# A change to a kernel

A Trainium2 kernel in Tile. Each change is traced through the code before it is run; then its result is given, and at the end why.

## The inputs

From the reference program:

~~~python
D_MODEL = 2048
BATCH = 1
SEQ = 512
DEPTH = 1
N_META = 16
SB_HEADS = 8
SB_HEAD_DIM = D_MODEL // 16
SB_WIDTH = SB_HEADS * SB_HEAD_DIM
POOL_WINDOWS = (2, 4, 8, 16)
POOL_GROUPS = len(POOL_WINDOWS)
POOL_WIDTH = D_MODEL // 2
POOL_GROUP_DIM = POOL_WIDTH // POOL_GROUPS
Q_BLOCK = 128
RMS_EPS = 1e-6
IN_SIZES = (SB_WIDTH, SB_WIDTH, SB_WIDTH, SB_WIDTH, POOL_WIDTH, POOL_WIDTH, D_MODEL, D_MODEL)
IN_COLS = sum(IN_SIZES)
DEPTH_2 = 2
MIX_WIDTH = D_MODEL
EPS = 1e-6
BLOCK = 128
NEG = -1e30
SWA_WIDTH = MIX_WIDTH // 2
SWA_HEAD_DIM = 64
SWA_Q_HEADS = SWA_WIDTH // SWA_HEAD_DIM
SWA_KV_HEADS = 2
SWA_GROUP = SWA_Q_HEADS // SWA_KV_HEADS
WINDOW = 128
MLA_WIDTH = MIX_WIDTH - SWA_WIDTH
MLA_V_DIM = 128
MLA_HEADS = MLA_WIDTH // MLA_V_DIM
MLA_NOPE_DIM = 128
MLA_ROPE_DIM = 64
MLA_QK_DIM = MLA_NOPE_DIM + MLA_ROPE_DIM
Q_LORA_RANK = 384
KV_LORA_RANK = 256
ROPE_THETA = 10000.0
A_Q = SWA_Q_HEADS * SWA_HEAD_DIM
A_KV = SWA_KV_HEADS * SWA_HEAD_DIM
A_GATE = SWA_WIDTH
def setup_inputs(seed=0):
    out = dict(first_inputs(seed))
    for name, value in second_inputs(seed + 1).items():
        if name != "x":
            out[name + "_2"] = value
    return out
def setup_inputs(seed=0):
    import zlib
    import numpy as np
    out = dict(_drawn_inputs(seed))
    spreads = {}
    factors = {'meta_tokens': 2.995,
     'norm_gain': 5.166,
     'attn_norm_g_2': 7.321,
     'swa_sinks_2': 29.784,
     'q_a_norm_g_2': 8.0,
     'kv_a_norm_g_2': 8.0,
     'final_norm_g_2': 8.096}
    for name, (base, spread) in spreads.items():
        noise = np.random.default_rng([zlib.crc32(name.encode()), seed]).standard_normal(out[name].shape)
        drawn = base * np.exp(spread * noise) if base else spread * noise
        out[name] = __import__('jax').numpy.asarray(drawn.astype(out[name].dtype))
    for name, factor in factors.items():
        out[name] = (out[name] * factor).astype(out[name].dtype)
    return out
~~~

## The kernel

This version passes the check below. Parts that the changes do not touch are left out, as marked.

~~~python
import numpy as np
import concourse.bass as bass
import concourse.tile as tile
from concourse import mybir
F32 = mybir.dt.float32
F32R = mybir.dt.float32r
AF = mybir.ActivationFunctionType
ALU = mybir.AluOpType
AX = mybir.AxisListType
PSUM = bass.MemoryType.PSUM
DRAM = bass.MemoryType.DRAM
P = 128
D = 2048
KT = D // P
S = 512
META = 16
NT = S + META
# ... lines 18 to 31 stand in the diff
ZN = [128, 128, 128, 128, 16]
def mmcost(n):
    return max(108.0, 216.0 * n / 512)
class Unit:
# ... lines 36 to 41 stand in the diff
        self.clock = 0.0
        self.gens = []
        self.side_live = 0
        self.hold = None
        self.held = []
    def U(self, name, dt=F32):
        return self.up.tile([P, UW], dt, tag="u", name=name)
    def UR(self, name):
        return self.U(name, F32R)
    def small(self, name):
        return self.smp.tile([P, 4], F32, tag="sm", name=name)
    def bank(self, name):
        return self.pp.tile([P, 512], F32, tag="b", name=name)
# ... lines 55 to 57 left out
    def done(self, n=1):
        self.side_live -= n
    def start(self, gen, ready=0.0):
        g = [gen, self.clock + ready, 0, False]
        self.gens.append(g)
        return g
    def advance(self, g):
        try:
            cost, delay, need = next(g[0])
# ... lines 67 to 78 left out
    def need(self, *gs):
        for g in gs:
            while not g[3]:
                if self.side_live + g[2] > SIDE_BANKS:
                    others = [x for x in self.gens if x is not g]
                    self.advance(others[0])
# ... lines 85 to 93 stand in the diff
                    self.clock += cost
                    self.poll()
            else:
# ... lines 97 to 142 stand in the diff
        mm(out, ah, bh, start=start, stop=False, skip_group_check=skip)
        mm(out, ah, bl, start=False, stop=False, skip_group_check=skip)
        mm(out, al, bh, start=False, stop=stop, skip_group_check=skip)
    def low(self, l, src, h, eng=None):
        (eng or self.nc.vector).tensor_tensor(l, src, h.bitcast(F32), ALU.subtract)
    def split(self, h, l, src, eng=None):
        self.nc.scalar.copy(h, src)
        self.low(l, src, h, eng)
    def gemm(self, chunk, kts, rhs, outs, first, last, off=0, m=P, stride=None):
        st = stride or m
        wh, wl = chunk
        for n, kt in enumerate(kts):
            sl = slice(off + n * st, off + n * st + m)
            xh, xl = rhs[kt]
            a, z = first and n == 0, last and n == len(kts) - 1
            mm = self.nc.tensor.matmul
            for w, x, s, e in ((wh, xh, a, False), (wh, xl, False, False), (wl, xh, False, z)):
                for ps, lo, hi in outs:
                    mm(ps, w[:, sl], x[:, lo:hi], start=s, stop=e)
            if n % 2 == 1 or n == len(kts) - 1:
                yield (2 if n % 2 else 1) * 3 * sum(mmcost(hi - lo) for _, lo, hi in outs)
# ... lines 164 to 176 left out
    def unit(self, src, rhs, evac, ntok=S, lo=0, kts=None, pre=None):
        nk = src.shape[-1] // P
        kts = kts or list(range(nk))
        chunks = [src[:, c:min(c + CH, nk * P)] for c in range(0, nk * P, CH)]
        def body():
# ... lines 182 to 186 left out
            else:
                h = ntok // 2
                b = [self.bank("pm"), self.bank("pm2")]
                outs = [(b[0][:, :h], lo, lo + h), (b[1][:, :h], lo + h, lo + ntok)]
            for c in range(len(chunks)):
                w = self.chunk()
# ... lines 193 to 206 stand in the diff
    def rsqrt(self, ms, out, n, cost=0):
        nc = self.nc
        y = self.U("rsy")
        t = self.U("rst")
        nc.scalar.activation(y[:, :n], ms[:, :n], AF.Ln)
        nc.scalar.activation(y[:, :n], y[:, :n], AF.Exp, scale=-0.5)
# ... lines 213 to 226 left out
    def rms_gen(self, acc, n, nfeat, out, delay=8000, fast=False):
        ones = None
        if not fast:
            yield 0, delay, 0
            acc, ones = self.halves(acc, n), self.trir[:, P:]
            delay = 2500
        yield 0, delay, 2
        ms = self.U("ms")
# ... lines 235 to 239 left out
    def halves(self, acc, n):
        h, l = self.UR("ach"), self.UR("acl")
        self.split(h[:, :n], l[:, :n], acc[:, :n])
        return [h, l]
# ... lines 244 to 248 left out
    def sigmoid_of(self, p, n=S):
        nc = self.nc
        e = self.U("sg")
        nc.vector.tensor_scalar(e[:, :n], p, -80.0, None, ALU.max)
        nc.scalar.activation(e[:, :n], e[:, :n], AF.Exp, scale=-1.0)
        nc.scalar.activation(e[:, :n], e[:, :n], AF.Ln, bias=1.0)
        nc.scalar.activation(e[:, :n], e[:, :n], AF.Exp, scale=-1.0)
        return e
    def build(self):
        nc, tc, i = self.nc, self.tc, self.i
        with tc.tile_pool(name="cst", bufs=1) as cp, tc.tile_pool(name="wp", bufs=1, reuse_waits="tile") as self.wp, \
                tc.tile_pool(name="up", bufs=U_BUFS, reuse_waits="tile") as self.up, \
                tc.tile_pool(name="smp", bufs=16, reuse_waits="tile") as self.smp, \
                tc.tile_pool(name="pp", bufs=8, space=PSUM, reuse_waits="tile") as self.pp, \
                tc.tile_pool(name="dp", bufs=1, space=DRAM) as self.dp, tc.manual_schedule():
            nc.scalar.preload_act_table_set("natural_log_exp_and_others")
            self.vec = cp.tile([P, V_END], F32, name="vec")
# ... lines 266 to 273 stand in the diff
            self.rsb = cp.tile([P, NT], F32, name="rsb")
            self.rsq = cp.tile([P, S], F32, name="rsq")
# ... lines 276 to 281 stand in the diff
                self.layer(plan, l)
            self.run(plan)
    def vcol(self, base, n):
# ... lines 285 to 315 stand in the diff
                for kt in range(KT):
                    sq = self.U("sq")
                    nc.scalar.activation(sq, xts[kt], AF.Square)
                    a, e = acc[kt % 2], (nc.gpsimd, nc.vector)[kt % 2]
                    if kt < 2:
                        e.tensor_copy(a, sq)
                    else:
# ... lines 323 to 336 stand in the diff
            def f(b):
                p, gs = self.U("p"), self.U("gs")
                nc.vector.tensor_tensor(p[:, :S], b, self.rsb[:, META:], ALU.mult)
                e = self.sigmoid_of(p[:, :S])
                nc.gpsimd.tensor_tensor(gs[:, :S], p[:, :S], e[:, :S], ALU.mult)
                d[key] = gs
            return f
        def ev_q(d):
            def f(b):
                q, h, l = self.U("q"), self.UR("qh"), self.UR("ql")
                nc.vector.tensor_tensor(q[:, :S], b, self.rsq, ALU.mult)
                self.split(h[:, :S], l[:, :S], q[:, :S])
                d["q"] = (h, l)
# ... lines 350 to 355 stand in the diff
            return t
        def ev_k(d):
            def f(b):
# ... lines 359 to 404 stand in the diff
                u = full(b, "uf")
                g = t // 2
                w = 2 << g
                cur, k = u, 1
                while k < w:
# ... lines 410 to 422 left out
        def mix(g):
            chunks = [i["w_pl"][g]]
            def body():
                w = self.chunk()
                self.need(ug.pop(2 * g), ug.pop(2 * g + 1))
                rhs = [us.pop(2 * g), us.pop(2 * g + 1)]
                for e in range(2):
                    b = self.bank("pm")
                    yield from self.gemm(w, [0, 1], rhs, [(b, 0, S)], True, True, off=e * P, stride=2 * P)
                    t = 2 * g + e
                    o, h, l = self.U("opf"), self.UR("oph"), self.UR("opl")
                    nc.vector.scalar_tensor_tensor(o[:, :S], b, self.vcol(V_PS, t), gps.pop(t)[:, :S], ALU.mult, ALU.mult)
# ... lines 435 to 480 stand in the diff
                if n == 0:
                    self.op.clear()
                    acc[0], acc[1] = self.U("acc1"), self.U("acc2")
                xr, hs, fg = xres.pop(n), self.U("hs"), self.U("fgx")
                nc.vector.tensor_tensor(hs[:, :S], b, xr[:, :S], ALU.add)
                nc.scalar.activation(fg[:, :S], hs[:, :S], AF.Copy, scale=self.vcol(V_FG, n))
                nc.sync.dma_start(self.xs[0][n], fg[:, :S])
                h, l = self.UR("xh"), self.UR("xl")
                g = self.vcol(V_G0, n)
                nc.scalar.activation(h[:, :S], fg[:, :S], AF.Copy, scale=g)
                nc.vector.scalar_tensor_tensor(l[:, :S], fg[:, :S], g, h[:, :S].bitcast(F32), ALU.mult, ALU.subtract)
# ... lines 492 to 499 left out
            def f():
                xres[n] = self.U("xr")
                nc.sync.dma_start(xres[n][:, :S], i["xT"][n][:, META:])
# ... lines 503 to 514 left out
        ms, m2, r2 = self.U("ms"), self.U("m2"), self.U("r2")
# ... lines 516 to 529 left out
    def stick(self, d):
        nc = self.nc
        mm = nc.tensor.matmul
# ... lines 533 to 575 left out
        def halves(b):
            s = spf[b]
            sp[b] = place(0, b)
            self.split(sp[b][0], sp[b][1], s, nc.gpsimd if b < 2 else None)
            if b == 4:
                cum[4] = sp[4]
            elif b:
                n2 = ZN[b + 1]
                nc.gpsimd.tensor_tensor(s[:n2, P:], s[:n2, P:], spf.pop(b + 1), ALU.add)
            return 0
# ... lines 586 to 613 left out
        for ops, need in (
            (((Z, 4), (Z, 3)), 1),
            (((soft, 4), (soft, 3), (Z, 2)), 1),
            (((halves, 4), (halves, 3), (soft, 2), (Z, 1)), 0),
            (((later, 3), (halves, 2), (soft, 1)), 0),
            (((later, 2), (halves, 1), (W, 4), (W, 3)), 1),
# ... lines 620 to 633 left out
        rest[0].clear()
        rest[2].clear()
        o = self.side_bank("o")
        c = 0
        for n, (x, y) in enumerate(((0, 0), (0, 1), (1, 0))):
            for b in range(5):
# ... lines 640 to 649 stand in the diff
        nc, i = self.nc, self.i
        X = self.X
        w2 = i["w_in_2"][l]
        st = {}
        def rs_ready():
            if self.norm is not None:
                self.need(self.norm)
# ... lines 657 to 663 left out
        def ev_ka(b):
            t = scaled(b, "kf")
            st["K"] = []
            for kv in range(2):
                hh, ll = self.UR("khh"), self.UR("kll")
                src = t[64 * kv:64 * kv + 64, :S]
# ... lines 670 to 677 left out
        def va_gen(t):
# ... lines 679 to 684 left out
            for kv in range(2):
                h = self.UR("vh")
                h3 = h[:, :S].rearrange("p (a c) -> p a c", a=4)
                src = p3[:, :, 64 * kv:64 * kv + 64]
# ... lines 689 to 693 left out
        def stack(t):
            sa, sb = self.UR("sa"), self.UR("sb")
# ... lines 696 to 701 left out
        self.ya = ya = []
        def ev_qa(n):
            def f(b):
                qs[n] = stack(scaled(b, "qf", self.rsq))
            return f
        def gate(b):
            p, gs = scaled(b, "p"), self.U("gs")
            e = self.sigmoid_of(p[:, :S])
            nc.gpsimd.tensor_tensor(gs[:, :S], p[:, :S], e[:, :S], ALU.mult)
            return gs
        def ev_ga(n):
            def f(b):
# ... lines 714 to 720 stand in the diff
        cf = {"q": [], "k": []}
        cn = {"q": [], "k": []}
        accs = {}
        def ev_c(key, n, last):
            def f(b):
                t = scaled(b, "cf")
                if n == 0:
                    accs[key] = self.U("cacc")
                sq = self.U("sq")
                nc.scalar.activation(sq[:, :S], t[:, :S], AF.Square)
                self.addto(accs[key], sq, S, n == 0)
                cf[key].append(t)
                if last:
                    st["g" + key] = self.start(norm_c(key))
            return f
        def norm_c(key):
# ... lines 737 to 741 left out
            base = V_QA + 3 * l if key == "q" else V_KV + 2 * l
            for n in range(nf):
                t = cf[key][n]
                h, lo = self.UR("cnh"), self.UR("cnl")
                nc.vector.scalar_tensor_tensor(t[:, :S], t[:, :S], self.vcol(base, n), rc[:, :S], ALU.mult, ALU.mult)
                self.split(h[:, :S], lo[:, :S], t[:, :S])
                cn[key].append((h, lo))
            cf[key].clear()
            yield 0, 0, 0
# ... lines 751 to 760 stand in the diff
            use(t1)
        def kr_unit():
            src = i["w_kr"][l]
            chunks = [(src[:, :512],), (src[:, 512:],)]
            def body():
                b = self.bank("pm")
                for c in range(2):
                    w = self.chunk()[0]
                    for n in range(8):
                        for p in range(2):
                            mm = nc.tensor.matmul
# ... lines 772 to 778 left out
                def use(r):
                    h, lo = self.UR("krh"), self.UR("krl")
                    nc.scalar.copy(h[:64, :S], r[:64, :S])
                    nc.scalar.copy(h[64:, :S], r[:64, :S])
                    self.low(lo[:64, :S], r[:64, :S], h[:64, :S])
                    self.low(lo[64:, :S], r[:64, :S], h[:64, :S])
# ... lines 785 to 790 stand in the diff
            plan.append(self.unit(w2[21 + n], X, ev_c("k", n, n == 1)))
# ... lines 792 to 794 left out
            def f(b):
                gb[n] = gate(b)
# ... lines 797 to 801 left out
        def head(h):
            hh, ll = self.UR("mh"), self.UR("ml")
            def f(b):
                nc.scalar.copy(hh[:, :S], b)
                self.low(ll[:, :S], b, hh[:, :S])
            return (hh, ll), f
        def proj(n):
            w = i["w_mla"][l, n]
            chunks = [w[:, 0:768], w[:, 768:1536], w[:, 1536:2176]]
            def body():
# ... lines 812 to 864 left out
            def f(b):
                xr = xres.pop(n)
                part[n] = self.U("part")
                nc.vector.tensor_tensor(part[n][:, :S], b, xr[:, :S], ALU.add)
# ... lines 869 to 871 left out
            def f():
                for j in ([0, 1] if n == 0 else [n + 1] if n + 1 < KT else []):
                    xr = xres[j] = self.U("xr")
                    nc.sync.dma_start(xr[:, :S], self.xs[l][j])
                    if l == 0:
                        nc.gpsimd.tensor_tensor(xr[:, :S], xr[:, :S], self.rs1, ALU.mult)
# ... lines 878 to 885 left out
        at = {0: [0], 3: [1], 7: [2], 10: [3]}
# ... lines 887 to 891 left out
        def drain():
# ... lines 893 to 896 left out
        plan.append(drain)
        acc = {}
# ... lines 899 to 971 left out
        def half(n, t):
            def body():
                if not t:
                    kept[n] = self.chunk()
                b = self.bank("pm")
                yield from self.gemm(kept[n], range(8), ybl, [(b[:, :H], t * H, t * H + H)], True, True)
                ev_last(n, t * H, t * H + H)(b)
            return Unit([] if t else [wo[n][:, CH:]], body)
        for n in range(KT - NL):
            plan.append(self.unit(wo[n][:, CH:], ybl, ev_last(n, 0, S)))
        for t in range(2):
            for n in range(KT - NL, KT):
                plan.append(half(n, t))
    def swa(self, l, n, S2, gs, kk, vv, ya):
# ... lines 986 to 993 stand in the diff
            slope = 2.0 ** (-8.0 * (hd + 1) / 16)
            s = [self.side_bank("s0"), self.side_bank("s1")]
            for qb in range(4):
                k0 = max(0, P * (qb - 1))
                o = s[qb // 2][:, (qb % 2) * 256:(qb % 2) * 256 + 256]
                q = S2[a][:, qb * P:qb * P + P]
                mm(o, q, kk[0][:, k0:k0 + 256], start=True, stop=False)
                mm(o, q, kk[1][:, k0:k0 + 256], start=False, stop=True)
            pb = [self.U("p0"), self.U("p1")]
# ... lines 1003 to 1009 stand in the diff
            yield 8 * 109, 3000, 0
            for qb in range(4):
                t = pb[qb // 2][:, (qb % 2) * 256:(qb % 2) * 256 + 256]
                nc.scalar.activation(t, t, AF.Exp, bias=m[:, qb:qb + 1], accum_out=sm[:, qb:qb + 1])
# ... lines 1014 to 1021 left out
        S2 = None
        yield 0, 3000, 2
        pt = {}
        for a in range(2):
            t = [self.side_bank("t0"), self.side_bank("t1")]
            pb = pr.pop(a)
            def tr(kb, qb):
                half = 0 if qb == kb + 1 or kb == 0 and qb == 0 else 1
# ... lines 1030 to 1045 left out
        y, h, lo = self.U("yf"), self.UR("yh"), self.UR("yl")
# ... lines 1047 to 1065 left out
        mm = nc.tensor.matmul
# ... lines 1067 to 1072 left out
        ms, sm = self.small("ms"), self.small("sm")
        pb = [self.U("p") for _ in range(3)]
# ... lines 1075 to 1110 left out
        where = {0: (0, 0), 1: (1, 0), 3: (1, 384), 2: (2, 0)}
# ... lines 1112 to 1124 left out
        pb = None
# ... lines 1126 to 1139 left out
        y, h, lo = self.U("yf"), self.UR("yh"), self.UR("yl")
# ... lines 1141 to 1145 left out
def layouts(v):
    c = np.ascontiguousarray
    f = np.float32
    def coltiles(w, n):
        k = w.shape[0] // P
        return c(w[:, :n * P].reshape(k, P, n, P).transpose(2, 1, 0, 3).reshape(n, P, k * P))
    def cols(g):
        return g.reshape(-1, P).T
# ... lines 1154 to 1160 stand in the diff
    a["w_pl"] = c(v["pool_w"][0].reshape(4, 2, P, 256).transpose(0, 2, 1, 3).reshape(4, P, 512))
    w2 = v["w_in_2"]
    full = np.concatenate([w2[:, :, :2944], w2[:, :, 3008:]], axis=2)
    a["w_in_2"] = np.stack([coltiles(full[l], 31) for l in range(2)])
    a["w_kr"] = c(w2[:, :, 2944:3008].reshape(2, KT, P, 64).transpose(0, 2, 1, 3).reshape(2, P, KT * 64))
    a["w_out_2"] = np.stack([coltiles(v["w_out_2"][l], 16) for l in range(2)])
# ... lines 1167 to 1183 left out
    a["vec"] = c(np.concatenate(vec, axis=1))
    k = np.zeros((P, C_END), f)
    r = np.arange(P)
    k[:, C_ID:C_ID + P] = np.eye(P)
    k[:, C_TRI:C_TRI + P] = -(r[:, None] >= r[None, :]).astype(f)
# ... lines 1189 to 1209 stand in the diff
        K(nc, tc, ins, out).build()
    res = run_bass_kernel_spmd(nc, [arrays], core_ids=[0])
    o = res.results[0]["out"].reshape(D, S)
    return np.ascontiguousarray(o.T).reshape(1, S, D)
~~~

## The check

Each version is built for the chip and then run in the instruction-level simulator with its race detector on. The run must end, and the outputs must be finite and agree with the reference within bounds. A version can fail by a data race, a semaphore race, a deadlock, NaN or inf, wrong values, a read of memory that it has not written, or a refusal by the build. The simulator fills memory that was never written with NaN and refuses most reads of bytes that still belong to an earlier tile. Tile gives a tile its slot at its first write; tiles of one tag take their slots in the order in which the code first writes them, while other ready work may be reordered; a deadlock over slots is found when the kernel is built.

## Change 1, to the kernel above

~~~diff
--- before.py
+++ after.py
@@ -18,14 +18,17 @@
 EPS = 1e-6
 UW = NT
 CH = 1024
-STAGE_BUFS = 3
+STAGE_BUFS = 5
 H_BUFS = 4
 L_BUFS = 4
 AHEAD = 3
-U_BUFS = 70
+U_BUFS = 75
+HALF = META + S // 2
+EVEN_ODD = [*range(0, KT, 2), *range(1, KT, 2)]
 SIDE_BANKS = 5
 STEP = 2500
-C_ID, C_TRI, C_MASK, C_D, C_COS, C_SIN, C_END = 0, 128, 256, 384, 1152, 1664, 2176
+C_ID, C_TRI, C_MASK, C_END = 0, 128, 256, 384
+L_COS, L_SIN, L_D, L_END = 0, 512, 1024, 1536
 V_NG, V_FG, V_G0, V_G1, V_FG2, V_PS, V_QA, V_KV, V_SK, V_END = 0, 16, 32, 48, 64, 80, 88, 94, 98, 130
 ZC0 = [0, 112, 240, 368, 496]
 ZW = [512, 400, 272, 144, 16]
@@ -36,6 +39,14 @@
     def __init__(self, chunks, body):
         self.chunks = chunks
         self.body = body
+class Job:
+    def __init__(self, load=None, src=None, acc=None, last=True, half=False):
+        self.load, self.src, self.acc, self.last, self.half = load, src, acc, last, half
+        self.tile = None
+        self.w = (load if load is not None else acc).shape[-1]
+class Group:
+    def __init__(self, blocks, X, evacs, cols, meta=0):
+        self.b, self.X, self.evacs, self.cols, self.meta = blocks, X, evacs, cols, meta
 class K:
     def __init__(self, nc, tc, ins, out):
         self.nc, self.tc, self.i, self.out = nc, tc, ins, out
@@ -85,9 +96,16 @@
                 else:
                     self.advance(g)
     def run(self, plan):
-        self.chunks = [c for u in plan if isinstance(u, Unit) for c in u.chunks]
-        self.ci = self.si = self.di = 0
-        self.staged, self.split_w = {}, {}
+        plan = self.expand(plan)
+        self.jobs = []
+        for u in plan:
+            if isinstance(u, Unit):
+                for c in u.chunks:
+                    if not isinstance(c, Job):
+                        c = Job(load=c[0], half=True) if isinstance(c, tuple) else Job(load=c)
+                    self.jobs.append(c)
+        self.ci = self.si = self.di = self.ai = self.raw = 0
+        self.split_w = {}
         for u in plan:
             if isinstance(u, Unit):
                 for cost in u.body():
@@ -97,46 +115,132 @@
                 u()
         self.need(*list(self.gens))
     def fetch(self, n):
-        while self.di < min(n, len(self.chunks), self.si + STAGE_BUFS):
-            ap = self.chunks[self.di]
-            half = isinstance(ap, tuple)
-            ap = ap[0] if half else ap
-            w = ap.shape[-1]
-            t = self.wp.tile([P, CH], F32, tag="ws", bufs=STAGE_BUFS, name="ws")
-            cuts = [0, 256, w] if self.di == 0 else [0, w]
-            for a, b in zip(cuts, cuts[1:]):
-                self.nc.sync.dma_start(t[:, a:b], ap[:, a:b])
-            self.staged[self.di] = (t, w, half)
+        while self.di < min(n, len(self.jobs)):
+            j = self.jobs[self.di]
+            if j.load is not None:
+                if self.raw >= STAGE_BUFS:
+                    break
+                self.raw += 1
+                t = j.tile = self.wp.tile([P, CH], F32, tag="ws", bufs=STAGE_BUFS, name="ws")
+                cuts = [0, 256, j.w] if self.di == 0 else [0, j.w]
+                for a, b in zip(cuts, cuts[1:]):
+                    self.nc.sync.dma_start(t[:, a:b], j.load[:, a:b])
             self.di += 1
+    def add(self, n):
+        while self.ai < min(n, self.di):
+            j = self.jobs[self.ai]
+            if j.acc is not None:
+                if j.src is not None:
+                    j.tile = j.src.tile
+                self.nc.gpsimd.dma_start(j.tile[:, :j.w], j.acc, accum_op=ALU.add)
+            self.ai += 1
     def ahead(self, n):
-        n = min(n, len(self.chunks))
+        n = min(n, len(self.jobs))
         while self.si < n:
             self.fetch(self.si + 1)
-            t, w, half = self.staged.pop(self.si)
+            self.add(self.si + 1)
+            j = self.jobs[self.si]
+            t, w = j.tile, j.w
             h = self.wp.tile([P, CH], F32R, tag="wh", bufs=H_BUFS, name="wh")
-            if half:
+            if j.half:
                 h3 = h.rearrange("p (k c) -> p k c", c=P)
                 t3 = t[:, :w].rearrange("p (k c) -> p k c", c=64)
                 self.nc.scalar.copy(h3[:, :, :64], t3)
                 self.nc.vector.tensor_tensor(h3[:, :, 64:], t3, h3[:, :, :64].bitcast(F32), ALU.subtract)
-                self.split_w[self.si] = (h, None)
-                self.si += 1
-                continue
-            l = self.wp.tile([P, CH], F32R, tag="wl", bufs=L_BUFS, name="wl")
-            cuts = [0, 256, w] if self.si == 0 else [0, w]
-            for a, b in zip(cuts, cuts[1:]):
-                self.nc.scalar.copy(h[:, a:b], t[:, a:b])
-                self.nc.vector.tensor_tensor(l[:, a:b], t[:, a:b], h[:, a:b].bitcast(F32), ALU.subtract)
-                if self.si == 0 and a == 0:
-                    self.first()
+                l = None
+            else:
+                l = self.wp.tile([P, CH], F32R, tag="wl", bufs=L_BUFS, name="wl")
+                cuts = [0, 256, w] if self.si == 0 else [0, w]
+                for a, b in zip(cuts, cuts[1:]):
+                    self.nc.scalar.copy(h[:, a:b], t[:, a:b])
+                    self.nc.vector.tensor_tensor(l[:, a:b], t[:, a:b], h[:, a:b].bitcast(F32), ALU.subtract)
+                    if self.si == 0 and a == 0:
+                        self.first()
             self.split_w[self.si] = (h, l)
+            if j.last:
+                self.raw -= 1
             self.si += 1
+            self.add(self.si + 2)
     def chunk(self):
         self.ahead(self.ci + 1 + AHEAD)
-        self.fetch(len(self.chunks))
+        self.fetch(self.si + STAGE_BUFS)
         w = self.split_w.pop(self.ci)
         self.ci += 1
         return w
+    def expand(self, plan):
+        out, left, mid = [], [], []
+        for n, u in enumerate(plan):
+            if isinstance(u, Group):
+                p1, p2, q5, p3, p6, p7, q4 = self.products(u)
+                l7, l4 = left or ([], [])
+                out += [p1, *l7, *mid, p2, q5, *l4, p3, p6]
+                left, mid = [[p7], [q4]], []
+            elif left and isinstance(u, Unit) and n + 1 < len(plan) and isinstance(plan[n + 1], Group):
+                mid.append(u)
+            elif left:
+                out += left[0] + [u] + left[1] if isinstance(u, Unit) else left[0] + left[1] + [u]
+                left = []
+            else:
+                out.append(u)
+        return out + [x for l in left for x in l]
+    def products(self, g):
+        nc = self.nc
+        b11, b21, b12, b22 = g.b
+        st = {}
+        lo, mid, hi = g.cols
+        lom = lo - g.meta
+        job = {"p1": Job(load=b11, last=False), "p2": Job(load=b21), "p3": Job(load=b22), "p7": Job(load=b12, acc=b22)}
+        job["q5"] = Job(src=job["p1"], acc=b12, last=False)
+        job["p6"] = Job(src=job["p1"], acc=b22, last=False)
+        job["q4"] = Job(src=job["p1"], acc=b21)
+        def product(key, op, region, first, after):
+            cols = slice(lom if key in ("p1", "p2", "p3", "p6") else lo, mid)
+            def body():
+                w = self.chunk()
+                if first:
+                    st[region] = self.bank("pm")
+                o = st[region][:, cols.start - lom:mid - lom]
+                mm = nc.tensor.matmul
+                wh, wl = w
+                nj = len(g.X)
+                for n in range(nj):
+                    xh, xl = g.X[n][op]
+                    src = slice(mid, hi) if op in ("A22", "S1", "S3") else cols
+                    xh, xl = xh[:, src], xl[:, src]
+                    sl = slice(n * P, n * P + P)
+                    mm(o, wh[:, sl], xh, start=first and n == 0, stop=False, skip_group_check=True)
+                    mm(o, wh[:, sl], xl, start=False, stop=False, skip_group_check=True)
+                    mm(o, wl[:, sl], xh, start=False, stop=n == nj - 1, skip_group_check=True)
+                    if n % 2:
+                        yield 6 * 118
+                after(st[region])
+            return Unit([job[key]], body)
+        wide, half = slice(0, mid - lom), slice(lo - lom, mid - lom)
+        one, two = slice(lom, mid), slice(mid, hi)
+        first_half = slice(lo, mid)
+        def after1(a):
+            st["s"], st["v"], st["y0"], st["y1"] = self.U("s15"), self.U("vw"), self.U("y0"), self.U("y1")
+            nc.scalar.copy(st["s"][:, one], a[:, wide])
+        def after2(a):
+            nc.scalar.copy(st["y0"][:, one], a[:, wide])
+        def after5(c):
+            nc.scalar.copy(st["s"][:, two], c[:, half])
+        def after6(b):
+            v = st["v"]
+            nc.vector.tensor_tensor(v[:, one], b[:, wide], st["s"][:, one], ALU.add)
+            nc.vector.tensor_tensor(st["y1"][:, one], st["c"][:, wide], v[:, one], ALU.subtract)
+        def after7(b):
+            v, s = st["v"], st["s"]
+            nc.vector.tensor_tensor(v[:, two], b[:, half], s[:, first_half], ALU.add)
+            nc.vector.tensor_tensor(st["y1"][:, two], s[:, two], v[:, two], ALU.subtract)
+            g.evacs[1](st["y1"])
+        def after4(b):
+            nc.vector.tensor_tensor(st["y0"][:, two], b[:, half], st["s"][:, first_half], ALU.add)
+            g.evacs[0](st["y0"])
+        return (product("p1", "A11", "a", True, after1), product("p2", "A12", "a", False, after2),
+                product("q5", "S1", "c", True, after5), product("p3", "S4", "c", False, lambda c: None),
+                product("p6", "S2", "b", True, after6), product("p7", "S3", "b", False, after7),
+                product("q4", "A22", "b", False, after4))
     def mm3(self, out, a, b, start, stop, skip=False):
         (ah, al), (bh, bl) = a, b
         mm = self.nc.tensor.matmul
@@ -193,14 +297,14 @@
                 yield from self.gemm(w, kts[c * 8:c * 8 + 8], rhs, outs, c == 0, c == len(chunks) - 1)
             self.evacuate(evac, b)
         return Unit(chunks, body)
-    def pair_unit(self, srcs, rhs, evacs, lo=0):
+    def pair_unit(self, srcs, rhs, evacs, lo=0, kts=list(range(KT))):
         chunks = [s[:, c * CH:c * CH + CH] for c in range(2) for s in srcs]
         def body():
             bs = [self.bank("pm") for _ in srcs]
             for c in range(2):
                 for n, b in enumerate(bs):
                     w = self.chunk()
-                    yield from self.gemm(w, list(range(c * 8, c * 8 + 8)), rhs, [(b[:, :S], lo, lo + S)], c == 0, c == 1)
+                    yield from self.gemm(w, kts[c * 8:c * 8 + 8], rhs, [(b[:, :S], lo, lo + S)], c == 0, c == 1)
                     if c == 1:
                         self.evacuate(evacs[n], b)
         return Unit(chunks, body)
@@ -266,8 +370,6 @@
             self.cst = cp.tile([P, C_END], F32, name="cst")
             self.ident = self.cst[:, C_ID:C_ID + P]
             self.maskneg = self.cst[:, C_MASK:C_MASK + P]
-            self.cos = self.cst[:, C_COS:C_COS + S]
-            self.sin = self.cst[:, C_SIN:C_SIN + S]
             self.ones = cp.tile([P, P], F32, name="ones")
             nc.vector.memset(self.ones, 1.0)
             self.trir = cp.tile([P, 2 * P], F32R, name="trir")
@@ -276,6 +378,7 @@
             self.rs1 = cp.tile([P, S], F32, name="rs1")
             self.v4 = [cp.tile([16, 2, P], F32R, name=f"v4_{n}") for n in range(2)]
             self.xs = [self.dp.tile([KT, P, S], F32, name=f"xs{n}") for n in range(2)]
+            self.smd = self.dp.tile([2 * KT, P, S], F32, name="smd")
             plan = []
             self.block1(plan)
             for l in range(2):
@@ -285,31 +388,32 @@
         return self.vec[:, base + n:base + n + 1]
     def block1(self, plan):
         nc, i = self.nc, self.i
-        self.X = []
+        self.X = [None] * KT
         st = {}
         def load():
             acc = [self.U("acc0"), self.U("acc1")]
-            xts = []
-            for kt in range(KT):
-                if kt in (1, 8, 12):
-                    self.fetch((1, 8, 12).index(kt) + 1)
-                xt = self.U("xt")
+            xts = {}
+            for n, kt in enumerate(EVEN_ODD):
+                if n in (1, 8, 12):
+                    self.fetch((1, 8, 12).index(n) + 1)
+                xt = xts[kt] = self.U("xt")
                 nc.sync.dma_start(xt[:, :NT], i["xT"][kt])
-                xts.append(xt)
-                if kt == 0:
+                if n == 0:
                     nc.sync.dma_start(self.vec, i["vec"])
+            done = []
             def scale_x():
-                kt = len(self.X)
+                kt = EVEN_ODD[len(done)]
+                done.append(kt)
                 xt = xts[kt]
                 h, l = self.UR("xh"), self.UR("xl")
                 g = self.vcol(V_NG, kt)
                 nc.scalar.activation(h, xt, AF.Copy, scale=g)
                 nc.vector.scalar_tensor_tensor(l, xt, g, h.bitcast(F32), ALU.mult, ALU.subtract)
-                self.X.append((h, l))
+                self.X[kt] = (h, l)
             self.first = scale_x
             for n in range(3):
                 self.ahead(n + 1)
-                while len(self.X) < (8, 12, KT)[n]:
+                while len(done) < (8, 12, KT)[n]:
                     scale_x()
             def sums():
                 nc.sync.dma_start(self.cst, i["cst"])
@@ -323,14 +427,37 @@
                         e.tensor_tensor(a, a, sq, ALU.add)
                     if kt % 2:
                         yield 0, 1000, 0
+                st["build"] = self.start(build(xts))
                 nc.scalar.copy(self.trir[:, :P], self.cst[:, C_TRI:C_TRI + P])
                 nc.vector.tensor_scalar(self.trir[:, P:], self.ones, -1.0, None, ALU.mult)
                 yield from self.rms_gen(acc, NT, D, self.rsb, 5000, True)
                 nc.vector.tensor_scalar(self.rsq, self.rsb[:, META:], P ** -0.5, None, ALU.mult)
             self.hold = self.start(sums(), 15000)
+        def build(xts):
+            for j in range(KT // 2):
+                x0, x1 = xts[2 * j], xts[2 * j + 1]
+                for n, x in ((0, x0), (1, x1)):
+                    nc.scalar.activation(x[:, :NT], x[:, :NT], AF.Copy, scale=self.vcol(V_NG, 2 * j + n))
+                yield 0, 900, 0
+                a, b = self.U("sa"), self.U("sb")
+                nc.vector.tensor_tensor(a[:, HALF:NT], x0[:, HALF:NT], x1[:, HALF:NT], ALU.subtract)
+                nc.gpsimd.tensor_tensor(b[:, HALF:NT], x0[:, META:HALF], x0[:, HALF:NT], ALU.subtract)
+                nc.vector.tensor_scalar(a[:, :META], x0[:, :META], -1.0, None, ALU.mult)
+                nc.vector.tensor_tensor(a[:, META:HALF], a[:, HALF:NT], x0[:, META:HALF], ALU.subtract)
+                nc.vector.tensor_tensor(b[:, :HALF], x1[:, :HALF], a[:, :HALF], ALU.add)
+                yield 0, 1500, 0
+                r = []
+                for t in (a, b):
+                    h, l = self.UR("sh"), self.UR("sl")
+                    self.split(h, l, t)
+                    r.append((h, l))
+                X0, X1 = self.X[2 * j], self.X[2 * j + 1]
+                self.XS.append({"A11": X0, "A12": X1, "A22": X1, "S1": r[0], "S2": r[0], "S3": r[1], "S4": r[1]})
+                yield 0, 2000, 0
         X = self.X
+        XS = self.XS = []
         hd = [dict() for _ in range(8)]
-        self.oa = []
+        self.oa, self.op = [], []
         def wt(n):
             return i["w_in"][n]
         def ev_gate(d, key):
@@ -350,6 +477,9 @@
             return f
         def full(b, name):
             t = self.U(name)
+            if not isinstance(b, list):
+                nc.vector.tensor_tensor(t[:, :NT], b[:, :NT], self.rsb[:, :NT], ALU.mult)
+                return t
             h = NT // 2
             for n in range(2):
                 nc.vector.tensor_tensor(t[:, n * h:n * h + h], b[n][:, :h], self.rsb[:, n * h:n * h + h], ALU.mult)
@@ -359,46 +489,29 @@
                 t, h, l = full(b, "k"), self.UR("kh"), self.UR("kl")
                 self.split(h, l, t, nc.gpsimd)
                 d["k"] = (h, l)
-                self.start(self.stick(d))
+                d["gen"] = self.start(self.stick(d))
             return f
         def ev_v(d):
             def f(b):
                 d["v"] = full(b, "v")
             return f
-        plan.append(load)
-        for h in range(8):
-            d = hd[h]
-            d["n"] = h
-            if h:
-                plan.append(self.unit(wt(24 + h), X, ev_gate(d, "gs"), lo=META))
-                plan.append(self.unit(wt(h), X, ev_q(d), lo=META))
-            else:
-                plan.append(self.pair_unit([wt(24), wt(0)], X, [ev_gate(d, "gs"), ev_q(d)], lo=META))
-            plan.append(self.unit(wt(16 + h), X, ev_v(d), ntok=NT))
-            plan.append(self.unit(wt(8 + h), X, ev_k(d), ntok=NT))
-        merged = [None] * KT
-        sm = {}
+        def group(n0, evacs, meta=0):
+            blocks = [i["w_in"][n][:, c:c + CH] for n in (n0, n0 + 1) for c in (0, CH)]
+            return Group(blocks, XS, evacs, (META, HALF, NT), meta)
+        def sig(n, p):
+            e = self.sigmoid_of(p)
+            nc.sync.dma_start(self.smd[n], e[:, :S])
         def ev_m(n):
             def f(b):
                 p = self.U("p")
                 nc.vector.tensor_tensor(p[:, :S], b, self.rsb[:, META:], ALU.mult)
-                sm[n] = self.sigmoid_of(p[:, :S])
-            return f
-        def ev_ya(n):
-            def f(b):
-                merged[n] = self.U("mg")
-                nc.vector.tensor_tensor(merged[n][:, :S], b, sm.pop(n)[:, :S], ALU.mult)
-            return f
-        LAG = 4
-        drain = lambda: self.need(*list(self.gens))
-        for n in range(KT + LAG):
-            if n < KT:
-                plan.append(self.unit(wt(48 + n), X, ev_m(n), lo=META))
-            if n == LAG - 1:
-                plan.append(drain)
-            if n >= LAG - 1 and n - LAG + 1 < KT:
-                plan.append(self.unit(i["w_au"][n - LAG + 1], self.oa, ev_ya(n - LAG + 1)))
-        self.op = []
+                sig(n, p[:, :S])
+            return f
+        def sv_m(n):
+            def f(y):
+                nc.vector.tensor_tensor(y[:, META:], y[:, META:], self.rsb[:, META:], ALU.mult)
+                sig(n, y[:, META:])
+            return f
         us, gps, ug = {}, {}, {}
         def ev_u(t):
             def f(b):
@@ -435,46 +548,65 @@
                     self.split(h[:, :S], l[:, :S], o[:, :S])
                     self.op.append((h, l))
             return Unit(chunks, body)
-        plan.append(lambda: self.oa.clear())
+        NP = 6
+        plan.append(load)
+        plan.append(self.pair_unit([wt(48), wt(49)], X, [ev_m(0), ev_m(1)], lo=META, kts=EVEN_ODD))
+        for n in range(2, NP):
+            plan.append(self.unit(wt(48 + n), X, ev_m(n), lo=META, kts=EVEN_ODD))
+        plan.append(lambda: self.need(st["build"]))
+        for n in range(NP, 2 * KT, 2):
+            plan.append(group(48 + n, (sv_m(n), sv_m(n + 1))))
+        plan.append(XS.clear)
+        for h in range(8):
+            d = hd[h]
+            d["n"] = h
+            plan.append(self.unit(wt(24 + h), X, ev_gate(d, "gs"), lo=META, kts=EVEN_ODD))
+            plan.append(self.unit(wt(h), X, ev_q(d), lo=META, kts=EVEN_ODD))
+            plan.append(self.unit(wt(16 + h), X, ev_v(d), ntok=NT, kts=EVEN_ODD))
+            plan.append(self.unit(wt(8 + h), X, ev_k(d), ntok=NT, kts=EVEN_ODD))
         for g in range(4):
             for t in (2 * g, 2 * g + 1):
-                plan.append(self.unit(wt(32 + t), X, ev_u(t), ntok=NT))
+                plan.append(self.unit(wt(32 + t), X, ev_u(t), ntok=NT, kts=EVEN_ODD))
             if g:
                 plan.append(mix(g - 1))
             for t in (2 * g, 2 * g + 1):
-                plan.append(self.unit(wt(40 + t), X, ev_gate(gps, t), lo=META))
-        plan.append(self.unit(wt(64), X, ev_m(0), lo=META))
-        plan.append(mix(3))
+                plan.append(self.unit(wt(40 + t), X, ev_gate(gps, t), lo=META, kts=EVEN_ODD))
+        merged = [None] * KT
+        sm = {}
+        def pre_s(base, n):
+            def f():
+                for j in ([0, 1] if n == 0 else [n + 1] if n + 1 < KT else []):
+                    sm[base + j] = self.U("sm")
+                    nc.sync.dma_start(sm[base + j][:, :S], self.smd[base + j])
+            return f
+        def ev_ya(n):
+            def f(b):
+                merged[n] = self.U("mg")
+                nc.vector.tensor_tensor(merged[n][:, :S], b, sm.pop(n)[:, :S], ALU.mult)
+            return f
+        def attention_done():
+            self.need(*list(self.gens))
+        plan.append(attention_done)
+        for n in range(KT):
+            plan.append(self.unit(i["w_au"][n], self.oa, ev_ya(n), pre=pre_s(0, n)))
+            if n == 3:
+                plan.append(mix(3))
+        plan.append(X.clear)
         ms = []
-        def fold(n):
-            t = merged[n]
-            h, l = self.UR("mh"), self.UR("ml")
-            self.split(h[:, :S], l[:, :S], t[:, :S], nc.gpsimd if n % 2 else None)
-            ms.append((h, l))
-            merged[n] = None
         def ev_yp(n):
             def f(b):
-                t = self.U("yp")
-                nc.vector.tensor_tensor(t[:, :S], b, sm.pop(n)[:, :S], ALU.mult)
-                nc.gpsimd.tensor_tensor(merged[n][:, :S], merged[n][:, :S], t[:, :S], ALU.add)
-                if n >= KT - 2:
-                    self.need(st["fold"])
-                    fold(n)
-            return f
-        for n in range(1, KT):
-            plan.append(self.unit(wt(64 + n), X, ev_m(n), lo=META))
-            if n < KT - 1:
-                plan.append(self.unit(i["w_pu"][n - 1], self.op, ev_yp(n - 1)))
-        def start_fold():
-            X.clear()
-            def folds():
-                for n in range(KT - 2):
-                    fold(n)
-                    yield 0, 600, 0
-            st["fold"] = self.start(folds())
-        plan.append(start_fold)
-        for n in (KT - 2, KT - 1):
-            plan.append(self.unit(i["w_pu"][n], self.op, ev_yp(n)))
+                if n == 0:
+                    self.oa.clear()
+                t, mg = self.U("yp"), merged[n]
+                nc.vector.tensor_tensor(t[:, :S], b, sm.pop(KT + n)[:, :S], ALU.mult)
+                nc.vector.tensor_tensor(t[:, :S], t[:, :S], mg[:, :S], ALU.add)
+                h, l = self.UR("mh"), self.UR("ml")
+                self.split(h[:, :S], l[:, :S], t[:, :S])
+                ms.append((h, l))
+                merged[n] = None
+            return f
+        for n in range(KT):
+            plan.append(self.unit(i["w_pu"][n], self.op, ev_yp(n), pre=pre_s(KT, n)))
         acc = {}
         def ev_out(n):
             def f(b):
@@ -640,10 +772,11 @@
                 vv = v4[:, x] if b == 4 else (vh, vl)[x][:, b * P:b * P + P]
                 mm(o[:, ZC0[b]:S], vv, am[b][y], start=n == 0 and b == 0, stop=n == 2 and b == 4, skip_group_check=True)
                 c += mmcost(ZW[b])
-        t, h, l = self.U("of"), self.UR("oh"), self.UR("ol")
+        t = self.U("of")
         nc.vector.tensor_tensor(t[:, :S], o, d.pop("gs")[:, :S], ALU.mult)
         self.done()
         yield c, 1500, 0
+        h, l = self.UR("oh"), self.UR("ol")
         self.split(h[:, :S], l[:, :S], t[:, :S])
         self.oa.append((h, l))
     def layer(self, plan, l):
@@ -714,7 +847,15 @@
                 self.need(st["gv"])
                 self.swa_last = self.start(self.swa(l, n, qs.pop(n), gate(b), st["K"][n // 4], st["V"][n // 4], ya), 3000)
             return f
+        def constants(**which):
+            def f():
+                for name, c in which.items():
+                    t = self.U("lc")
+                    nc.sync.dma_start(t[:, :S], i["lay"][:, c:c + S])
+                    setattr(self, name, t)
+            return f
         plan.append(self.pair_unit([w2[8], w2[9]], X, [ev_ka, ev_va]))
+        plan.append(constants(dist=L_D))
         for n in range(8):
             plan.append(self.unit(w2[n], X, ev_qa(n)))
             plan.append(self.unit(w2[10 + n], X, ev_ga(n)))
@@ -751,10 +892,10 @@
         def rope(x, n, use):
             t1, t2 = self.U("rp1"), self.U("rp2")
             yield 0, 800, 0
-            nc.gpsimd.tensor_tensor(t1[:n, :S], x[:n, :S], self.cos[:n], ALU.mult)
+            nc.gpsimd.tensor_tensor(t1[:n, :S], x[:n, :S], self.cos[:n, :S], ALU.mult)
             for a in range(0, n, 32):
                 o = a + 32 if a % 64 == 0 else a - 32
-                nc.vector.tensor_tensor(t2[o:o + 32, :S], x[a:a + 32, :S], self.sin[a:a + 32], ALU.mult)
+                nc.vector.tensor_tensor(t2[o:o + 32, :S], x[a:a + 32, :S], self.sin[a:a + 32, :S], ALU.mult)
             yield 0, 2500, 0
             nc.gpsimd.tensor_tensor(t1[:n, :S], t1[:n, :S], t2[:n, :S], ALU.add)
             yield 0, 1500, 0
@@ -785,6 +926,7 @@
                     st["KR"] = (h, lo)
                 st["gr"] = self.start(rope(x, 64, use))
             return Unit(chunks, body)
+        plan.append(constants(cos=L_COS, sin=L_SIN))
         for n in range(3):
             plan.append(self.unit(w2[18 + n], X, ev_c("q", n, n == 2)))
         for n in range(2):
@@ -986,8 +1128,9 @@
         nc = self.nc
         mm = nc.tensor.matmul
         ps, pr = {}, {}
-        D0 = self.cst[:, C_D:C_D + 512]
-        D1 = self.cst[:, C_D + 256:C_D + 768]
+        halves = lambda t: t[:, :S].rearrange("p (a b) -> p a b", a=2)
+        D0 = halves(self.dist)
+        D1 = self.dist[:, 256:S].unsqueeze(1).to_broadcast([P, 2, 256])
         for a in range(2):
             yield 0, 0, 2
             hd = 2 * n + a
@@ -1003,7 +1146,7 @@
             m, sm, es = self.small("m"), self.small("sm"), self.small("es")
             sink = self.vcol(V_SK, 16 * l + hd)
             for c in range(2):
-                nc.vector.scalar_tensor_tensor(pb[c][:, :S], (D0, D1)[c], -slope, s[c], ALU.mult, ALU.add)
+                nc.vector.scalar_tensor_tensor(halves(pb[c]), (D0, D1)[c], -slope, halves(s[c]), ALU.mult, ALU.add)
                 nc.vector.tensor_reduce(m[:, 2 * c:2 * c + 2], pb[c][:, :S].rearrange("p (a b) -> p a b", a=2), AX.X, ALU.max)
             nc.vector.tensor_scalar(m, m, sink, -1.0, ALU.max, ALU.mult)
             self.done(2)
@@ -1154,7 +1297,8 @@
     a = {}
     hs = np.concatenate([v["meta_tokens"], v["x"][0]], axis=0)
     a["xT"] = c(hs.T.reshape(KT, P, NT))
-    a["w_in"] = coltiles(v["w_in"][0], 80)
+    even_odd = lambda w: c(w.reshape(w.shape[0], P, 8, 2, P).transpose(0, 1, 3, 2, 4).reshape(w.shape))
+    a["w_in"] = even_odd(coltiles(v["w_in"][0], 80))
     a["w_au"] = coltiles(v["w_attn_up"][0], 16)
     a["w_pu"] = coltiles(v["w_pool_up"][0], 16)
     a["w_out"] = coltiles(v["w_out"][0], 16)
@@ -1189,21 +1333,22 @@
     k[:, C_MASK:C_MASK + P] = np.where(r[None, :] <= r[:, None], 0.0, -1e30)
     d0 = r[:, None] - np.arange(256)[None, :]
     d1 = d0 + P
-    for n, d in enumerate((d0, d1, d1)):
-        k[:, C_D + 256 * n:C_D + 256 * n + 256] = np.where((d >= 0) & (d < P), d, 1e33)
+    lay = np.zeros((P, L_END), f)
+    for n, d in enumerate((d0, d1)):
+        lay[:, L_D + 256 * n:L_D + 256 * n + 256] = np.where((d >= 0) & (d < P), d, 1e33)
     pos = np.arange(S, dtype=f)
     inv = (10000.0 ** (-np.arange(0, 64, 2) / 64)).astype(f)
     ang = (inv[:, None] * pos[None, :]).astype(f)
     cs, sn = np.cos(ang), np.sin(ang)
-    k[:, C_COS:C_COS + S] = np.tile(cs, (4, 1))
-    k[:, C_SIN:C_SIN + S] = np.concatenate([sn, -sn, sn, -sn], axis=0)
-    a["cst"] = k
+    lay[:, L_COS:L_COS + S] = np.tile(cs, (4, 1))
+    lay[:, L_SIN:L_SIN + S] = np.concatenate([sn, -sn, sn, -sn], axis=0)
+    a["cst"], a["lay"] = k, lay
     return a
 def kernel(**inputs):
     import concourse.bacc as bacc
     from concourse.bass_utils import run_bass_kernel_spmd
     arrays = layouts({n: np.asarray(t) for n, t in inputs.items()})
-    nc = bacc.Bacc("TRN2", target_bir_lowering=False, num_devices=1)
+    nc = bacc.Bacc("TRN2", target_bir_lowering=False, num_devices=1, dynamic_dma_scratch_size=4096)
     ins = {n: nc.dram_tensor(n, t.shape, mybir.dt.from_np(t.dtype), kind="ExternalInput").ap() for n, t in arrays.items()}
     out = nc.dram_tensor("out", (KT, P, S), F32, kind="ExternalOutput").ap()
     with tile.TileContext(nc) as tc:
~~~

### Trace

1. Hunks in order.
   - Constants: STAGE_BUFS 3→5, U_BUFS 70→75; `cst` shrinks to 384 columns; a new `lay` array holds cos, sin and distances.
   - `Job` and `Group` are added; `run`, `fetch`, `add`, `ahead` are rewritten around jobs. Tag `ws` gains accumulating gpsimd DMAs.
   - `expand`/`products`: seven-product multiply of two output tiles by two token halves, in PSUM regions a, b, c.
   - `pair_unit` gets `kts`; `self.smd` (DRAM) holds 32 gates.
   - `load` goes even tiles first; `build` fills `XS`; block 1 is reordered; folds are removed.
   - `stick` creates its `oh`/`ol` later; `constants` loads `lc` tiles; `swa` uses `self.dist`; `layouts` permutes `w_in`; DMA scratch becomes 4096.

2. Space, in bytes per partition.
   - `u`: 75·2112 = 158400. `ws`: 5·4096 = 20480. `wh` and `wl`: 32768. Sum 211648.
   - cst 1536, vec 520 (544 padded), ones 512, trir 1024, rsb 2112, rsq 2048, rs1 2048, v4 2048, small tiles 16·32 = 512. Sum 12384.
   - Total 224032 against 229376 − 4096, of which about 225,100 is usable: about 1,100 free. The old version by the same sum is 212448 of about 212,800, about 400 free, so anything unseen took at most about 400. It fits.

3. Is the 4 KiB scratch enough for the new SWDGE DMAs? The Trainium skill puts the rings on two groups of 16 partitions with 16-byte descriptors: 16·4096/16 = 4096 descriptors a group. One accumulate moves 128 rows of 4 KiB, on the order of 128 pairs. fp32 accumulate without cast, SBUF destination, issued from GpSimd, is the permitted form.

4. Are the blocks right? `even_odd` puts k tiles 0,2,..,14 in the first 1024 columns. Blocks for (n0, n0+1) × (0, CH) unpack as `b11, b21, b12, b22` = even/n0, odd/n0, even/n0+1, odd/n0+1. `XS[j]` holds tiles 2j and 2j+1, matching slice j. Ordinary units take `EVEN_ODD[:8]` then `[8:]`, and every printed `w_in` unit passes `kts=EVEN_ODD`.

5. Algebra, with A21, A22 the second token half.
   - `a[:, HALF:NT]` = A21−A22 (S1); `a[:, META:HALF]` = S1−A11 (S2); `b[:, HALF:NT]` = A11−A21 (S3); `b[:, :HALF]` = A12+S2 (S4). Columns 0–15 are written in both, so `split(h, l, t)` over 528 columns reads no unwritten byte.
   - Weights: q5 = B11+B12, p6 = that+B22, q4 = that+B21, p7 = B12+B22.
   - y1 first half: P5+P3−P6−P1. The A11B12 term: P5 has no A11; P3 gives −A11B22; −P6 gives A11(B11+B12+B22); −P1 removes A11B11, leaving A11B12. The A12B22 term comes from P3; A21 and A22 cancel. Correct.
   - y1 second half: P5−(P6+P7+P1) is (A21−A22)(B11+B12) − (A21−A22−A11)(B11+B12+B22) − (A11−A21)(B12+B22) − A11B11 = A21B12 + A22B22. Correct.
   - y0 second half adds A22(B11+B12+B21+B22) to P6+P7+P1, giving A21B11 + A22B21. Correct.

6. PSUM. Each region is its own bank; `cols` is 16:272, so outputs are 0:256. Only the region's first matmul has start, so p2, p3, p7 and q4 add where bits are set. ACT and DVE read a region between two products; Tile orders engine pairs within a bank. Live main banks: previous b with a, then previous b with c, within the three outside SIDE_BANKS.

7. Does an accumulate overwrite a tile before its earlier value is split? `add(self.si + 2)` after the increment means job m is added after the split of m−2 has been issued.
   - First group: p1 m, p2 m+1, q5 m+2: added after p1's split. p6 at m+4: after q5's split at m+2.
   - Steady: p1 m, old p7 m+1, p2 m+2, q5 m+3, old q4 m+4, p3 m+5, p6 m+6, next p1 m+7, p7 m+8, q4 m+11. All later than needed.
   - Last: `XS.clear` is no Unit, so p7 m+7, q4 m+8: after p6's split at m+6. Tile sees each as a write to `ws` and makes it wait for the reads. The skill warns that an accumulate holds nothing between its read and write; a semaphore wait before it, from the load or split, answers that.

8. Can `ws` starve? `raw` counts loads until the last job of the tile. When job `si` is the next to be fetched, only held p1 tiles count: at most two of five, so `fetch(si+1)` cannot break short. Slots come from a free pool, so a long-lived p1 does not block the others. Every wait points at earlier issued work.

9. `u` tiles. Build at j=7: X 32, XS 32, two xt, sa, sb = 68, with p and e 70. The old code bears on whether xts linger: with X 32, oa 16, merged 12, sm 3, p and e it already holds 65 of 70, and 16 xts more would not fit, so xts are freed after their last access. Groups: 64 plus s, v, y0, y1, next s; v is done before `sg`, so about 70. Pool at g=3: X 32, oa 16, op 8, us 8, gps 2 and temporaries, about 70; oa stands where merged stood. Later stages drop X. Layers add at most three `lc` to the former 70 limit. Stick's full working set is in left-out lines; five extra slots point the safe way.

10. Readiness. `st["build"]` is set in `sums` after about 15 µs + 8 µs; the lambda comes after six units of about 10 µs. `rsb` is written around 31 µs, before the first `sv_m`. `attention_done` drains all generators before `w_au` reads `oa`, and mix(3) then finds its inputs. `smd[n]` and `smd[16+n]` are written by wt(48+n) and wt(64+n), read by `pre_s`; the DRAM tile is tracked.

11. `swa`: D0 is (d0, d1), D1 is d1 broadcast twice, equal to the old (d1, d1). All operands are [P, 2, 256], with one PSUM input. `dist` is loaded before the first `ev_ga`, cos and sin before the rope units. Uses in left-out lines cannot be checked.

12. Weighing: no fault was followed to a failure. The riskiest access is the in-place accumulate into p1's tile, closed by `self.add(self.si + 2)` with Tile's tracked wait; next is slot pressure in `u`. Rounding grows only slightly, since all products keep three hi/lo terms. The forecast is a pass.

Verdict before the run: it passes the check (chance of passing: 82 in 100).

### Result

The version passed the check. It also gave the right result on a Trainium2 chip.

## Why change 1 passed

A near version deadlocked:

~~~text
DeadlockException: Deadlock detected!
Tile pl_1200 (needed by I-1201, InstTensorScalarPtr from kernel.py::540) is waiting for a slot of tag 'u' of pool 'up' (bufs=70); all of that tag's slots are held by plh_1098, pll_1099, s15_1028, sh_476, sh_480, sh_562, sh_566, sh_624, sh_628, sh_678, sh_682, sh_740, sh_744, sh_794, sh_798, sh_811, sh_815, sh_828, sh_832, sl_477, sl_481, sl_563, sl_567, sl_625, sl_629, sl_679, sl_683, sl_741, sl_745, sl_795, sl_799, sl_812, sl_816, sl_829, sl_833, uf_1165, win_1167, xh_136, xh_142, xh_146, xh_150, xh_154, xh_158, xh_162, xh_166, xh_174, xh_178, xh_182, xh_186, xh_194, xh_198, xh_202, xh_206, x [cut]
[cut]
~~~

From that version to this one (the hunks that bear on the fault; 14 others are left out):

~~~diff
--- before.py
+++ after.py
@@ -19,14 +19,15 @@
 UW = NT
 CH = 1024
-STAGE_BUFS = 6
+STAGE_BUFS = 5
 H_BUFS = 4
 L_BUFS = 4
 AHEAD = 3
-U_BUFS = 70
+U_BUFS = 75
 HALF = META + S // 2
 EVEN_ODD = [*range(0, KT, 2), *range(1, KT, 2)]
 SIDE_BANKS = 5
 STEP = 2500
-C_ID, C_TRI, C_MASK, C_D, C_COS, C_SIN, C_END = 0, 128, 256, 384, 1152, 1664, 2176
+C_ID, C_TRI, C_MASK, C_END = 0, 128, 256, 384
+L_COS, L_SIN, L_D, L_END = 0, 512, 1024, 1536
 V_NG, V_FG, V_G0, V_G1, V_FG2, V_PS, V_QA, V_KV, V_SK, V_END = 0, 16, 32, 48, 64, 80, 88, 94, 98, 130
 ZC0 = [0, 112, 240, 368, 496]
@@ -564,42 +555,21 @@
             plan.append(self.unit(wt(48 + n), X, ev_m(n), lo=META, kts=EVEN_ODD))
         plan.append(lambda: self.need(st["build"]))
-        for g in range(4):
-            plan.append(group(32 + 2 * g, (ev_u(2 * g), ev_u(2 * g + 1)), META))
-            if g:
-                plan.append(mix(g - 1))
-            plan.append(group(40 + 2 * g, (sv_gate(gps, 2 * g), sv_gate(gps, 2 * g + 1))))
         for n in range(NP, 2 * KT, 2):
             plan.append(group(48 + n, (sv_m(n), sv_m(n + 1))))
-            if n == NP:
-                plan.append(mix(3))
         plan.append(XS.clear)
-        op = []
-        def load_op():
-            for t in range(8):
-                o = self.U("opr")
-                nc.sync.dma_start(o[:, :S], self.opd[t])
-                yield 0, 3000, 0
-                h, l = self.UR("oph"), self.UR("opl")
-                self.split(h[:, :S], l[:, :S], o[:, :S])
-                op.append((h, l))
-        def load_oa():
-            for h in range(6):
-                while not hd[h]["gen"][3]:
-                    yield 0, 1000, 0
-                o = self.U("oar")
-                nc.sync.dma_start(o[:, :S], self.oad[h])
-                yield 0, 3000, 0
-                hh, l = self.UR("oh"), self.UR("ol")
-                self.split(hh[:, :S], l[:, :S], o[:, :S])
-                self.oa[h] = (hh, l)
         for h in range(8):
             d = hd[h]
             d["n"] = h
             plan.append(self.unit(wt(24 + h), X, ev_gate(d, "gs"), lo=META, kts=EVEN_ODD))
-            if h == 7:
-                plan.append(lambda: st.update(op=self.start(load_op())))
             plan.append(self.unit(wt(h), X, ev_q(d), lo=META, kts=EVEN_ODD))
             plan.append(self.unit(wt(16 + h), X, ev_v(d), ntok=NT, kts=EVEN_ODD))
             plan.append(self.unit(wt(8 + h), X, ev_k(d), ntok=NT, kts=EVEN_ODD))
+        for g in range(4):
+            for t in (2 * g, 2 * g + 1):
+                plan.append(self.unit(wt(32 + t), X, ev_u(t), ntok=NT, kts=EVEN_ODD))
+            if g:
+                plan.append(mix(g - 1))
+            for t in (2 * g, 2 * g + 1):
+                plan.append(self.unit(wt(40 + t), X, ev_gate(gps, t), lo=META, kts=EVEN_ODD))
         merged = [None] * KT
         sm = {}
~~~

The place that the near version's message points at is the slots of tag `u`, 75 here, while `X` (32 tiles) and `XS` (32) are both alive. In the printed plan the group loop is followed by `plan.append(XS.clear)`, and every `ev_u` unit comes after it. In the group loop only gates for `smd` share those 64 slots: `s15`, `vw`, `y0`, `y1` and the next `s15` make 69, and `sg` comes when `vw` is finished.

The near version ran `group(32 + 2 * g, (ev_u(2 * g), ev_u(2 * g + 1)), META)` among the groups, with `U_BUFS = 70`. Its message lists 16 `sh` and 16 `sl` tiles, one `plh`/`pll` pair, `s15_1028`, `uf_1165` and `win_1167`. With 32 `X` tiles (likely, the list is cut) that is 69; the 70th holder stands in the cut part (likely a `y0`), and `pl_1200` found no slot. The sum tiles were still needed by later groups, so waiting freed nothing.

The rule, from the message: a first write needs a free slot of its tag, and if all its holders are freed only by instructions that must come after it, the build stops. Among other hunks, this version differs in the order and in five more slots; either alone was not run.

The trace in hindsight. The forecast was right. Step 9 is the deciding one, but it closes on "about 70" for groups and pool, and it admits that stick's working set is in left-out lines; step 12 then ranks slot pressure second, behind the accumulate. Recounted, groups reach 64 + 5 = 69, and the pool at g=3 holds 32 + 16 + 8 + 8 + 2 = 66 before temporaries. Step 2 recounts to 224032 of about 225,100. Step 7's job indices and step 5's algebra recount as stated. Step 10's times are estimates. The pass settles the doubts on slots and on left-out uses of constants; the chip result shows the accumulates right in that run.

To carry over. When a change keeps a second large set of tiles alive in a shared tag, count that tag's live tiles at each kind of unit run during that time, evacuation temporaries included, and check that units with long-lived outputs come after the set's last use, or that the tag has slots for those outputs too.
